# A change to a kernel

A Trainium2 kernel in Tile. Each change is traced through the code before it is run; then its result is given, and at the end why.

## The reference

~~~python
import jax
import jax.numpy as jnp
from jax import lax
import numpy as np
D_MODEL = 1024
BATCH = 1
SEQ = 512
DEPTH = 1
GRID_W = 64
HEAD_DIM = 64
NA_HEADS = 8
NA_WIN_H = 8
NA_WIN_W = 16
GQA_HEADS = 8
GQA_KV_HEADS = 2
Q_BLOCK = 128
ROPE_THETA = 10000.0
PEER_HEADS = 8
PEER_NKEYS = 128
PEER_EXPERTS = PEER_NKEYS * PEER_NKEYS
PEER_QDIM = 256
PEER_HALF = PEER_QDIM // 2
PEER_TOPK = 16
PEER_CHUNK = 128
EPS = 1e-6
NA_WIDTH = NA_HEADS * HEAD_DIM
GQA_Q_WIDTH = GQA_HEADS * HEAD_DIM
GQA_KV_WIDTH = GQA_KV_HEADS * HEAD_DIM
IN_SPLITS = (NA_WIDTH, NA_WIDTH, NA_WIDTH, GQA_Q_WIDTH, GQA_KV_WIDTH, GQA_KV_WIDTH, D_MODEL, D_MODEL)
IN_WIDTH = sum(IN_SPLITS)
IN_SPLIT_POINTS = tuple(int(p) for p in np.cumsum(IN_SPLITS)[:-1])
kernel_name = "hybrid_natten_gqa_peer_encoder"
def rmsnorm(x, g):
    xf = x.astype(jnp.float32)
    y = xf * lax.rsqrt(jnp.mean(xf * xf, axis=-1, keepdims=True) + EPS)
    return (y * g.astype(jnp.float32)).astype(x.dtype)
def neighbourhood_attention(q, k, v, rpb):
    b, s, h, dh = q.shape
    rows = s // GRID_W
    kh = min(NA_WIN_H, rows)
    q = q.reshape(b, rows, GRID_W, h, dh)
    k = k.reshape(b, rows, GRID_W, h, dh)
    v = v.reshape(b, rows, GRID_W, h, dh)
    r = jnp.arange(rows)
    row_start = jnp.clip(r - kh // 2, 0, rows - kh)
    key_rows = row_start[:, None] + jnp.arange(kh)[None, :]
    k_g = k[:, key_rows]
    v_g = v[:, key_rows]
    c = jnp.arange(GRID_W)
    col_start = jnp.clip(c - NA_WIN_W // 2, 0, GRID_W - NA_WIN_W)
    in_win = (c[None, :] >= col_start[:, None]) & (c[None, :] < col_start[:, None] + NA_WIN_W)
    dr = key_rows - r[:, None] + (NA_WIN_H - 1)
    dc = jnp.clip(c[None, :] - c[:, None], -(NA_WIN_W - 1), NA_WIN_W - 1) + (NA_WIN_W - 1)
    bias = rpb[:, dr[:, None, :, None], dc[None, :, None, :]].astype(jnp.float32)
    scores = jnp.einsum("brqhd,brkwhd->bhrqkw", q, k_g).astype(jnp.float32) * (dh ** -0.5) + bias[None]
    scores = jnp.where(in_win[:, None, :], scores, -jnp.inf)
    probs = jax.nn.softmax(scores.reshape(b, h, rows, GRID_W, kh * GRID_W), axis=-1)
    probs = probs.reshape(b, h, rows, GRID_W, kh, GRID_W).astype(v.dtype)
    out = jnp.einsum("bhrqkw,brkwhd->brqhd", probs, v_g)
    return out.reshape(b, s, h * dh)
def _rotate(x, ang):
    half = x.shape[-1] // 2
    x1, x2 = x[..., :half], x[..., half:]
    cos = jnp.cos(ang)[None, :, None, :]
    sin = jnp.sin(ang)[None, :, None, :]
    return jnp.concatenate([x1 * cos - x2 * sin, x2 * cos + x1 * sin], axis=-1)
def axial_rope(x):
    b, s, h, dh = x.shape
    sec = dh // 2
    nf = sec // 2
    t = jnp.arange(s)
    inv = ROPE_THETA ** (-jnp.arange(nf, dtype=jnp.float32) / nf)
    ang_r = (t // GRID_W).astype(jnp.float32)[:, None] * inv[None, :]
    ang_c = (t % GRID_W).astype(jnp.float32)[:, None] * inv[None, :]
    xf = x.astype(jnp.float32)
    out = jnp.concatenate([_rotate(xf[..., :sec], ang_r), _rotate(xf[..., sec:], ang_c)], axis=-1)
    return out.astype(x.dtype)
def gqa_attention(q, k, v):
    b, s, h, dh = q.shape
    hkv = k.shape[2]
    grp = h // hkv
    nblk = s // Q_BLOCK
    qb = q.reshape(b, nblk, Q_BLOCK, hkv, grp, dh).transpose(1, 0, 2, 3, 4, 5)
    scale = dh ** -0.5
    def block(qblk):
        sc = jnp.einsum("bqngd,bknd->bngqk", qblk, k).astype(jnp.float32) * scale
        p = jax.nn.softmax(sc, axis=-1).astype(v.dtype)
        return jnp.einsum("bngqk,bknd->bqngd", p, v)
    out = lax.map(block, qb)
    return out.transpose(1, 0, 2, 3, 4, 5).reshape(b, s, h * dh)
def peer(xn, w_q, sub_keys, u, v):
    b, s, d = xn.shape
    t = b * s
    xt = xn.reshape(t, d)
    q = (xt @ w_q).reshape(t, PEER_HEADS, 2, PEER_HALF)
    sc = jnp.einsum("thpc,hpnc->thpn", q, sub_keys).astype(jnp.float32)
    top_s, top_i = lax.top_k(sc, PEER_TOPK)
    cand_s = (top_s[:, :, 0, :, None] + top_s[:, :, 1, None, :]).reshape(t, PEER_HEADS, PEER_TOPK * PEER_TOPK)
    cand_i = (top_i[:, :, 0, :, None] * PEER_NKEYS + top_i[:, :, 1, None, :]).reshape(t, PEER_HEADS, PEER_TOPK * PEER_TOPK)
    best_s, best_pos = lax.top_k(cand_s, PEER_TOPK)
    idx = jnp.take_along_axis(cand_i, best_pos, axis=-1)
    gate = jax.nn.softmax(best_s, axis=-1)
    nchunk = t // PEER_CHUNK
    x_c = xt.reshape(nchunk, PEER_CHUNK, d)
    i_c = idx.reshape(nchunk, PEER_CHUNK, PEER_HEADS * PEER_TOPK)
    g_c = gate.reshape(nchunk, PEER_CHUNK, PEER_HEADS * PEER_TOPK)
    def chunk(args):
        xc, ic, gc = args
        uc = u[ic]
        act = jnp.einsum("cd,ced->ce", xc, uc).astype(jnp.float32)
        hid = (jax.nn.gelu(act, approximate=False) * gc).astype(xc.dtype)
        return jnp.einsum("ce,ced->cd", hid, v[ic])
    out = lax.map(chunk, (x_c, i_c, g_c))
    return out.reshape(b, s, d)
def setup_inputs(seed: int = 0) -> dict:
    key = jax.random.key(seed)
    ks = jax.random.split(key, 16)
    f32 = jnp.float32
    nrm = lambda k, shape, scale: jax.random.normal(k, shape, f32) * scale
    return {
        "x": nrm(ks[0], (BATCH, SEQ, D_MODEL), 1.0),
        "norm1_g": 1.0 + nrm(ks[1], (DEPTH, D_MODEL), 0.1),
        "w_in": nrm(ks[2], (DEPTH, D_MODEL, IN_WIDTH), D_MODEL ** -0.5),
        "na_rpb": nrm(ks[3], (DEPTH, NA_HEADS, 2 * NA_WIN_H - 1, 2 * NA_WIN_W - 1), 0.5),
        "gqa_q_norm_g": 1.0 + nrm(ks[4], (DEPTH, HEAD_DIM), 0.1),
        "gqa_k_norm_g": 1.0 + nrm(ks[5], (DEPTH, HEAD_DIM), 0.1),
        "w_proj_a": nrm(ks[6], (DEPTH, NA_WIDTH, D_MODEL), NA_WIDTH ** -0.5),
        "w_proj_b": nrm(ks[7], (DEPTH, GQA_Q_WIDTH, D_MODEL), GQA_Q_WIDTH ** -0.5),
        "w_out": nrm(ks[8], (DEPTH, D_MODEL, D_MODEL), D_MODEL ** -0.5),
        "norm2_g": 1.0 + nrm(ks[9], (DEPTH, D_MODEL), 0.1),
        "peer_w_q": nrm(ks[10], (DEPTH, D_MODEL, PEER_HEADS * PEER_QDIM), D_MODEL ** -0.5),
        "peer_sub_keys": nrm(ks[11], (DEPTH, PEER_HEADS, 2, PEER_NKEYS, PEER_HALF), PEER_HALF ** -0.5),
        "peer_u": nrm(ks[12], (DEPTH, PEER_EXPERTS, D_MODEL), D_MODEL ** -0.5),
        "peer_v": nrm(ks[13], (DEPTH, PEER_EXPERTS, D_MODEL), PEER_HEADS ** -0.5),
        "norm_f_g": 1.0 + nrm(ks[14], (D_MODEL,), 0.1),
    }
def reference(x, norm1_g, w_in, na_rpb, gqa_q_norm_g, gqa_k_norm_g, w_proj_a, w_proj_b, w_out,
              norm2_g, peer_w_q, peer_sub_keys, peer_u, peer_v, norm_f_g):
    b, s, _ = x.shape
    for l in range(DEPTH):
        h = rmsnorm(x, norm1_g[l])
        proj = h @ w_in[l]
        qa, ka, va, qb, kb, vb, ga, gb = jnp.split(proj, IN_SPLIT_POINTS, axis=-1)
        ya = neighbourhood_attention(
            qa.reshape(b, s, NA_HEADS, HEAD_DIM),
            ka.reshape(b, s, NA_HEADS, HEAD_DIM),
            va.reshape(b, s, NA_HEADS, HEAD_DIM),
            na_rpb[l])
        qh = axial_rope(rmsnorm(qb.reshape(b, s, GQA_HEADS, HEAD_DIM), gqa_q_norm_g[l]))
        kh = axial_rope(rmsnorm(kb.reshape(b, s, GQA_KV_HEADS, HEAD_DIM), gqa_k_norm_g[l]))
        yb = gqa_attention(qh, kh, vb.reshape(b, s, GQA_KV_HEADS, HEAD_DIM))
        merged = jax.nn.sigmoid(ga) * (ya @ w_proj_a[l]) + jax.nn.sigmoid(gb) * (yb @ w_proj_b[l])
        x = x + merged @ w_out[l]
        x = x + peer(rmsnorm(x, norm2_g[l]), peer_w_q[l], peer_sub_keys[l], peer_u[l], peer_v[l])
    return rmsnorm(x, norm_f_g)
_drawn_inputs = setup_inputs
def setup_inputs(seed=0):
    import zlib
    import numpy as np
    out = dict(_drawn_inputs(seed))
    spreads = {}
    factors = {'gqa_q_norm_g': 4.656, 'gqa_k_norm_g': 4.395}
    for name, (base, spread) in spreads.items():
        noise = np.random.default_rng([zlib.crc32(name.encode()), seed]).standard_normal(out[name].shape)
        drawn = base * np.exp(spread * noise) if base else spread * noise
        out[name] = jnp.asarray(drawn.astype(out[name].dtype))
    for name, factor in factors.items():
        out[name] = (out[name] * factor).astype(out[name].dtype)
    return out
~~~

## The kernel

This version passes the check below. Parts that the changes do not touch are left out, as marked.

~~~python
from contextlib import ExitStack
import numpy as np
import concourse.bass as bass
import concourse.bacc as bacc
import concourse.tile as tile
from concourse import mybir
from concourse.masks import make_identity
from concourse._compat import with_exitstack
F32 = mybir.dt.float32
F32R = mybir.dt.float32r
I32 = mybir.dt.int32
U32 = mybir.dt.uint32
# ... lines 13 to 15 left out
AX = mybir.AxisListType
PSUM = bass.MemoryType.PSUM
DRAM = bass.MemoryType.DRAM
P = 128
S = 512
D = 1024
NT = 4
KD = 8
H = 8
DH = 64
NK = 128
TOPK = 16
EPS = 1e-6
# ... lines 29 to 36 stand in the diff
CAND = ((0, 16), (16, 8), (24, 5), (29, 4), (33, 3))
NCAND = 50
@with_exitstack
def tile_block(ctx, tc, x, out, g1, g2, gfr, gq, gk, w_in, w_a, w_b, w_o, w_q,
               rpb, keys, u_rows, u_blk, v_blk, rope_c, rope_s, mask, iota):
# ... lines 42 to 44 left out
    vec = nc.vector
    pool = nc.gpsimd
    const = ctx.enter_context(tc.tile_pool(name="const", bufs=1))
    wp = ctx.enter_context(tc.tile_pool(name="wp", bufs=4))
    xp = ctx.enter_context(tc.tile_pool(name="xp", bufs=1))
# ... lines 50 to 70 stand in the diff
        act(hi, src, AF.Copy, scale=scale)
        if isinstance(scale, float) and scale == 1.0:
            vec.tensor_tensor(out=lo, in0=src, in1=hi.bitcast(F32), op=ALU.subtract)
        else:
            vec.scalar_tensor_tensor(out=lo, in0=src, scalar=scale, in1=hi.bitcast(F32),
                                     op0=ALU.mult, op1=ALU.subtract)
    def acc3(ps, pairs, pin=False):
# ... lines 78 to 84 left out
    def rstd_of(ss, n, width, p, dst=None):
        m = p.tile([P, n], F32, name="ms")
        vec.tensor_scalar(out=m, in0=ss, scalar1=1.0 / width, scalar2=EPS, op0=ALU.mult, op1=ALU.add)
        r = p.tile([P, n], F32, name="rstd") if dst is None else dst
        t = p.tile([P, n], F32, name="rt")
        act(r, m, AF.Sqrt)
        vec.reciprocal(out=r, in_=r)
        vec.tensor_tensor(out=t, in0=r, in1=r, op=ALU.mult)
        vec.tensor_tensor(out=t, in0=t, in1=m, op=ALU.mult)
        vec.tensor_scalar(out=t, in0=t, scalar1=-0.5, scalar2=1.5, op0=ALU.mult, op1=ALU.add)
        vec.tensor_tensor(out=r, in0=r, in1=t, op=ALU.mult)
        return r
    dp = ctx.enter_context(tc.tile_pool(name="dp", bufs=1, space=DRAM))
    bdram = dp.tile([H, P, 512], F32, name="bdram")
    gdram = dp.tile([P, TD // CH, P * CH], F32, name="gdram")
    def rstd_int(ss, shape, width, p, tag):
        m = p.tile(shape, F32, name="rm" + tag)
        vec.tensor_scalar(out=m, in0=ss, scalar1=1.0 / width, scalar2=EPS, op0=ALU.mult, op1=ALU.add)
        r = p.tile(shape, F32, name="rr" + tag)
        t = p.tile(shape, F32, name="rt" + tag)
        vec.tensor_copy(out=t, in_=m.bitcast(I32))
        vec.tensor_scalar(out=r.bitcast(I32), in0=t, scalar1=-0.5, scalar2=1597463007.0,
                          op0=ALU.mult, op1=ALU.add)
        vec.tensor_scalar(out=m, in0=m, scalar1=-0.5, scalar2=None, op0=ALU.mult)
        for _ in range(4):
            vec.tensor_tensor(out=t, in0=r, in1=r, op=ALU.mult)
            vec.tensor_tensor(out=t, in0=t, in1=m, op=ALU.mult)
            vec.scalar_tensor_tensor(out=r, in0=t, scalar=1.5, in1=r, op0=ALU.add, op1=ALU.mult)
        return r
    x_t = xp.tile([P, NT, D], F32, name="x_t")
    nc.sync.dma_start(x_t[:, 0], x[0:P])
# ... lines 116 to 128 stand in the diff
            for k in range(4):
                nc.tensor.transpose(ps[:, k * P:(k + 1) * P],
                                    src[:, (kk * 4 + k) * P:(kk * 4 + k + 1) * P], ident)
            sl = (slice(None), slice(kk * 4, kk * 4 + 4), slice(tt * P, (tt + 1) * P))
            split(xh[sl], xl[sl], ps.rearrange("p (k t) -> p k t", k=4))
    def proj_T(piece, eng=pool):
        hi, lo = load_split(piece, eng)
        ps = psm.tile([P, S], F32, name="ps_mm")
# ... lines 137 to 144 stand in the diff
            for k in range(KD):
                hi, lo = pieces[k // 4]
                sl = slice((k % 4) * 256, (k % 4 + 1) * 256)
                lh, ll = lhs(k, tt)
# ... lines 149 to 154 stand in the diff
    with ExitStack() as pa:
# ... lines 156 to 199 stand in the diff
            g5 = g.rearrange("p (s h f) -> p s h f", s=2, h=2)
            for hf in range(2):
                for sec in range(2):
                    o = sec * 32 + hf * 16
# ... lines 204 to 217 left out
        def stack_T(stk, dst, tt):
            ps = psa.tile([P, S], F32, name="ps_t")
            for j in range(4):
                nc.tensor.transpose(ps[:, j * P:(j + 1) * P], stk[:, j].bitcast(F32), ident)
            for j in range(4):
# ... lines 223 to 281 stand in the diff
                lhs = qs[h % 4][:, qt * P:(qt + 1) * P]
                mm(ps, lhs, kkh[kv], start=True, stop=False)
                mm(ps, lhs, kkl[kv], start=False, stop=True)
                nm = sm.tile([P, 1], F32, name="nm")
# ... lines 286 to 292 stand in the diff
                vec.reciprocal(out=ri, in_=sm_)
                vec.tensor_scalar(out=pr_, in0=pr_, scalar1=ri, scalar2=None, op0=ALU.mult)
                pt = psa.tile([P, S], F32, name="ps_t")
                for kt in range(NT):
                    nc.tensor.transpose(pt[:, kt * P:(kt + 1) * P], pr_[:, kt * P:(kt + 1) * P], ident)
                split(pth[:, :, q2 * P:(q2 + 1) * P], ptl[:, :, q2 * P:(q2 + 1) * P],
                      pt.rearrange("p (k q) -> p k q", k=NT))
            po = psa.tile([P, S], F32, name="ps_o")
            for kt in range(NT):
# ... lines 302 to 318 stand in the diff
                    pool.tensor_tensor(
                        out=bias[:, hh, kd].rearrange("p (r c) -> p r c", r=8),
                        in0=bv[:, :, off:off + 32],
                        in1=msk[:, kd].rearrange("p (r c) -> p r c", r=8), op=ALU.add)
# ... lines 323 to 341 left out
            for qt in range(NT):
                ws = WSTART[qt]
                ps = psa.tile([P, S], F32, name="ps_s")
                for hh in range(2):
                    lhs = qS[hh][:, qt * P:(qt + 1) * P]
# ... lines 347 to 353 stand in the diff
                    vec.tensor_tensor_reduce(
                        out=sb[:, hh * 256:(hh + 1) * 256].rearrange("p (c r) -> p c r", r=8),
                        in0=ps[:, hh * 256:(hh + 1) * 256].rearrange("p (c r) -> p c r", r=8),
                        in1=bias[:, hh, KIND[qt]].rearrange("p (r c) -> p c r", r=8),
                        scale=1.0, scalar=-3.0e38, op0=ALU.add, op1=ALU.max,
                        accum_out=mx[:, hh:hh + 1])
                vec.tensor_scalar(out=nm, in0=mx, scalar1=-1.0, scalar2=None, op0=ALU.mult)
                for hh in range(2):
                    act(sb[:, hh * 256:(hh + 1) * 256], sb[:, hh * 256:(hh + 1) * 256], AF.Exp,
                        bias=nm[:, hh:hh + 1], accum_out=sums[:, qt, hh:hh + 1])
# ... lines 364 to 370 stand in the diff
                    vec.tensor_copy(out=pts, in_=pt)
                for hh in range(2):
                    for kt in range(2):
# ... lines 374 to 377 left out
                        else:
                            v = vs[:, qt - 1 + kt]
                        hc = (2 * c + hh) * DH
                        mm(po[:, qt * P + hh * DH:qt * P + (hh + 1) * DH],
                           pts[:, (hh * 2 + kt) * P:(hh * 2 + kt + 1) * P], v[:, hc:hc + DH],
# ... lines 383 to 389 stand in the diff
            for tt in range(NT):
# ... lines 391 to 443 stand in the diff
                               wt[1][:, base + k * P:base + (k + 1) * P], y[k][0], y[k][1])
                              for k in range(4)])
# ... lines 446 to 454 stand in the diff
                return mer[k][0][:, tt * P:(tt + 1) * P], mer[k][1][:, tt * P:(tt + 1) * P]
            def emit_x(tt, ps, blk=blk):
                xs = x_t[:, tt, blk * 256:(blk + 1) * 256]
# ... lines 458 to 464 stand in the diff
            r = rstd_of(st, 1, D, sm, rs3 if tt == ND else None)
            xn = pm.tile([P, D], F32, name="xn")
# ... lines 467 to 473 stand in the diff
    codeV = gp.tile([P, P], I32, name="codeV")
    gateG = gp.tile([P, P], F32, name="gateG")
    gelu_bl = []
    def layer1(j, keep, eng, pin=False):
        uh, ul = load_split(u_blk[j], eng)
        ps = psm.tile([P, S], F32, name="ps_mm")
        acc3(ps[:, :TD], [(uh[:, k * P:(k + 1) * P], ul[:, k * P:(k + 1) * P],
                           xh[:, k, :TD], xl[:, k, :TD]) for k in range(KD)], pin)
# ... lines 482 to 493 stand in the diff
        vec.tensor_copy(out=iox, in_=iota_t[:, :NCAND].unsqueeze(2).broadcast_to([P, NCAND, TOPK]))
        def topk(vals, idx, src, w):
            vec.max(out=vals[:, 0:8], in_=src)
            vec.max_index(out=idx[:, 0:8], in_max=vals[:, 0:8], in_values=src)
# ... lines 498 to 512 left out
        def scores(h):
# ... lines 514 to 522 left out
            for t2 in range(2):
                ps = psb.tile([P, S], F32, name="ps_s", bufs=4)
                for z in range(4):
                    tt, half = t2 * 2 + z // 2, z % 2
# ... lines 527 to 531 left out
        def select(sc, n, bvs, cds):
# ... lines 533 to 550 left out
            for z in range(n):
                eq = sp.tile([P, NCAND, TOPK], BF16, name="eq")
                vec.tensor_tensor(out=eq, in0=iox, in1=bf[:, z].unsqueeze(1).broadcast_to([P, NCAND, TOPK]),
                                  op=ALU.is_equal)
                eqc = sp.tile([P, NCAND, TOPK], F32, name="eqc")
                pool.tensor_tensor(out=eqc, in0=eq,
# ... lines 557 to 579 stand in the diff
                if nbl[0] < NB:
                    gelu_bl.append(layer1(nbl[0], blp, eng, pin))
                    nbl[0] += 1
        for h in range(H):
            sc = scores(h)
            select(sc, NT, lambda z: bv[:, z, h], lambda z: codes[:, z, h])
# ... lines 586 to 613 stand in the diff
                t = ch * CH + t4 * 4
                pk = ijg[t // P]
                c = t % P
                oi = stp.tile([P, 4, P], F32, name="oh_i")
                oj = stp.tile([P, 4, P], F32, name="oh_j")
                bc = lambda z: ijb[t // P][:, z, c:c + 4]
# ... lines 620 to 632 stand in the diff
                    bj = stp.tile([P, P, 4], BF16, name="bh_j")
                    vec.tensor_tensor(out=bj, in0=io4, in1=bc(1).unsqueeze(1).broadcast_to([P, P, 4]),
                                      op=ALU.is_equal)
                    act(oj, bj.rearrange("p i t -> p t i"), AF.Copy)
                ps = psb.tile([P, S], F32, name="ps_s", bufs=4)
                for z in range(4):
                    mm(ps[:, z * P:(z + 1) * P], oi[:, z], oj[:, z], start=True, stop=True)
# ... lines 640 to 658 stand in the diff
    yg = gp.tile([P, D], F32, name="yg")
# ... lines 660 to 670 stand in the diff
        hh = dq.tile([P, TD], F32R, name="hh")
        hl = dq.tile([P, TD], F32R, name="hl")
# ... lines 673 to 679 stand in the diff
            for st_, mv in ((hh, vh), (hh, vl), (hl, vh)):
                for hf in range(2):
                    mm(accs[tt][hf], st_[:, ts_], mv[:, hf * S:(hf + 1) * S],
                       start=j == 0 and st_ is hh and mv is vh,
# ... lines 684 to 686 left out
    def gather_u(p):
# ... lines 688 to 692 left out
        vec.scalar_tensor_tensor(out=jk, in0=t, scalar=1.0, in1=xg, op0=ALU.mult, op1=ALU.mult,
                                 accum_out=actg[:, p:p + 1])
# ... lines 695 to 699 left out
        vec.scalar_tensor_tensor(out=yg, in0=t, scalar=hidg[:, p:p + 1], in1=yg, op0=ALU.mult, op1=ALU.add)
    def act_g(b):
        sl = slice(b * 16, (b + 1) * 16)
        act(hidg[:, sl], actg[:, sl], AF.Gelu)
        vec.tensor_tensor(out=hidg[:, sl], in0=hidg[:, sl], in1=gateG[:, sl], op=ALU.mult)
# ... lines 705 to 723 left out
                pv += 1
    while pv < P:
# ... lines 726 to 747 stand in the diff
    inv = (np.float32(10000.0) ** (-np.arange(16, dtype=np.float32) / np.float32(16))).astype(np.float32)
    ar = r.astype(np.float32)[:, None] * inv[None]
# ... lines 750 to 753 left out
    mask = np.zeros((P, 3, 8, 32), np.float32)
    for kd, qt in ((0, 1), (1, 0), (2, 3)):
        qc = qt * 16 + np.arange(P) // 8
        kc = WSTART[qt] // 8 + np.arange(32)
        st = np.clip(qc - 8, 0, 48)
# ... lines 759 to 768 left out
def _arrays(x, norm1_g, w_in, na_rpb, gqa_q_norm_g, gqa_k_norm_g, w_proj_a, w_proj_b, w_out,
# ... lines 770 to 778 left out
    qa, ka, va, qb, kb, vb, ga, gb = np.split(w, np.cumsum([512, 512, 512, 512, 128, 128, 1024])[:], axis=1)
# ... lines 780 to 782 left out
    for nm, w in (("w_a", w_proj_a), ("w_b", w_proj_b)):
# ... lines 784 to 786 left out
    rp = np.asarray(na_rpb)[0]
# ... lines 788 to 812 left out
~~~

## The check

Each version is built for the chip and then run in the instruction-level simulator with its race detector on. The run must end, and the outputs must be finite and agree with the reference within bounds. A version can fail by a data race, a semaphore race, a deadlock, NaN or inf, wrong values, a read of memory that it has not written, or a refusal by the build. The simulator fills memory that was never written with NaN and refuses most reads of bytes that still belong to an earlier tile. Tile gives a tile its slot at its first write; tiles of one tag take their slots in the order in which the code first writes them, while other ready work may be reordered; a deadlock over slots is found when the kernel is built.

## Change 1, to the kernel above

~~~diff
--- before.py
+++ after.py
@@ -29,8 +29,7 @@
 ND = 3
 TD = ND * P
 NB = 22
-NE = 5
-CH = 16
+CH = 32
 NEG = -1.0e30
 WSTART = (0, 64, 192, 256)
 KIND = (1, 0, 0, 2)
@@ -50,21 +49,22 @@
     psm = ctx.enter_context(tc.tile_pool(name="psm", bufs=2, space=PSUM))
     ident = const.tile([P, P], F32, name="ident")
     make_identity(nc, ident)
+    warm = const.tile([P, 1], F32, name="warm")
+    vec.memset(warm, 1.0)
+    act(warm, warm, AF.Sqrt)
     iota_t = const.tile([P, P], F32, name="iota_t")
     gbuf = const.tile([P, D], F32, name="gbuf")
     def bcast(v, n):
         return bass.AP(tensor=v.tensor, offset=v.offset, ap=[[0, P], [1, n]])
-    wm = [None]
-    def load_split(src, eng=pool, tag=None):
-        raw = wp.tile([P, D], F32, name="raw", bufs=3)
+    def load_split(src, eng=pool, rawp=None):
+        if rawp is None:
+            raw = wp.tile([P, D], F32, name="raw", bufs=3)
+        else:
+            raw = rawp.tile([P, D], F32, name="raw2")
         nc.sync.dma_start(raw, src)
-        if tag:
-            hi = wm[0].tile([P, D], F32R, name="mhi")
-            lo = wm[0].tile([P, D], F32R, name="mlo")
-        else:
-            hi = wp.tile([P, D], F32R, name="whi")
-            lo = wp.tile([P, D], F32R, name="wlo")
+        hi = wp.tile([P, D], F32R, name="whi")
         act(hi, raw, AF.Copy)
+        lo = wp.tile([P, D], F32R, name="wlo")
         eng.tensor_tensor(out=lo, in0=raw, in1=hi.bitcast(F32), op=ALU.subtract)
         return hi, lo
     def split(hi, lo, src, scale=1.0):
@@ -116,13 +116,14 @@
     nc.scalar.dma_start(gbuf, bcast(g1, D))
     for tt in range(1, NT):
         nc.sync.dma_start(x_t[:, tt], x[tt * P:(tt + 1) * P])
+    xh = xp.tile([P, KD, S], F32R, name="xh")
+    xl = xp.tile([P, KD, S], F32R, name="xl")
+    kv_w = [load_split(w_in[28], vec), load_split(w_in[29], pool)]
     nc.sync.dma_start(iota_t, iota)
     for cq in range(16):
-        pool.dma_start(out=bdram[:, cq * 8:(cq + 1) * 8, :496],
-                       in_=bass.AP(tensor=rpb.tensor, offset=rpb.offset + 1 + cq,
-                                   ap=[[960, H], [64, 8], [1, 496]]))
-    xh = xp.tile([P, KD, S], F32R, name="xh")
-    xl = xp.tile([P, KD, S], F32R, name="xl")
+        nc.sync.dma_start(out=bdram[:, cq * 8:(cq + 1) * 8, :496],
+                          in_=bass.AP(tensor=rpb.tensor, offset=rpb.offset + 1 + cq,
+                                      ap=[[960, H], [64, 8], [1, 496]]))
     def to_T(src, tt, pst):
         for kk in range(2):
             ps = pst.tile([P, S], F32, name="ps_t")
@@ -137,8 +138,7 @@
         acc3(ps, [(hi[:, k * P:(k + 1) * P], lo[:, k * P:(k + 1) * P], xh[:, k], xl[:, k])
                   for k in range(KD)])
         return ps
-    def proj_N(piece0, piece1, lhs, emit, engs=(pool, pool)):
-        pieces = [load_split(piece0, engs[0]), load_split(piece1, engs[1])]
+    def proj_N(pieces, lhs, emit):
         for tt in range(NT):
             ps = psm.tile([P, S], F32, name="ps_mm")
             pairs = []
@@ -149,6 +149,8 @@
                 pairs.append((lh, ll, hi[:, sl], lo[:, sl]))
             acc3(ps[:, :256], pairs)
             emit(tt, ps[:, :256])
+    def pair(w, i):
+        return [load_split(w[i], vec), load_split(w[i + 1], pool)]
     def x_lhs(k, tt):
         return xh[:, k, tt * P:(tt + 1) * P], xl[:, k, tt * P:(tt + 1) * P]
     rs3 = const.tile([P, 1], F32, name="rs3")
@@ -156,44 +158,38 @@
         psa = pa.enter_context(tc.tile_pool(name="psa", bufs=2, space=PSUM))
         sm = pa.enter_context(tc.tile_pool(name="sm", bufs=4))
         yv = x_t.rearrange("p a (b s) -> p (a b) s", b=2)
-        ep = pa.enter_context(tc.tile_pool(name="ep", bufs=NE))
-        sq0 = wp.tile([P, D], F32, name="raw", bufs=3)
         for tt in range(NT):
             ss = sm.tile([P, 1], F32, name="ss1")
-            act(sq0, x_t[:, tt], AF.Square, accum_out=ss)
+            act(xl[:, 2 * tt:2 * tt + 2].rearrange("p a b -> p (a b)"), x_t[:, tt], AF.Square, accum_out=ss)
             rs = rstd_of(ss, 1, D, sm)
             vec.scalar_tensor_tensor(out=x_t[:, tt], in0=x_t[:, tt], scalar=rs, in1=gbuf,
                                      op0=ALU.mult, op1=ALU.mult)
             to_T(x_t[:, tt], tt, psa)
         nc.sync.dma_start(gbuf, bcast(g2, D))
-        pt_ = pa.enter_context(ExitStack())
-        c2 = pt_.enter_context(tc.tile_pool(name="c2", bufs=15))
-        vap = pt_.enter_context(tc.tile_pool(name="vap", bufs=1))
-        rp = pt_.enter_context(tc.tile_pool(name="rp", bufs=1))
-        pw = pt_.enter_context(tc.tile_pool(name="pw", bufs=2))
-        def t2k(dt):
-            t = c2.tile([P, S], F32, name="c2t")
-            return t.bitcast(dt) if dt != F32 else t
-        va = vap.tile([P, NT, S], F32, name="va")
-        vs = vap.tile([P, NT - 1, S], F32, name="vs")
-        vb = vap.tile([P, NT, 2, P], F32R, name="vb")
-        msk = vap.tile([P, 3, 256], F32, name="msk")
-        nc.sync.dma_start(msk, mask)
-        kkh = [t2k(F32R) for _ in range(2)]
-        kkl = [t2k(F32R) for _ in range(2)]
-        trig = pw.tile([P, S], F32, name="prob", bufs=3)
+        pg_ = pa.enter_context(ExitStack())
+        gqp = pg_.enter_context(tc.tile_pool(name="gqp", bufs=1, side="right"))
+        pn_ = pa.enter_context(ExitStack())
+        nap = pn_.enter_context(tc.tile_pool(name="nap", bufs=1))
+        vb = gqp.tile([P, NT, 2, P], F32R, name="vb")
+        kkh = [gqp.tile([P, S], F32R, name="kkh%d" % i) for i in range(2)]
+        kkl = [gqp.tile([P, S], F32R, name="kkl%d" % i) for i in range(2)]
+        va = nap.tile([P, NT, S], F32, name="va")
+        vs = nap.tile([P, NT - 1, S], F32, name="vs")
+        msk = nap.tile([P, 3, 256], F32, name="msk")
+        trig = gqp.tile([P, S], F32, name="prob", bufs=3)
         cs = trig[:, :256].rearrange("p (t d) -> p t d", t=NT)
         sn = trig[:, 256:].rearrange("p (t d) -> p t d", t=NT)
         nc.sync.dma_start(cs, rope_c)
         nc.sync.dma_start(sn, rope_s)
-        gqt = rp.tile([P, DH], F32, name="gqt")
+        gqt = gqp.tile([P, DH], F32, name="gqt")
         nc.sync.dma_start(gqt, bcast(gq, DH))
-        gkt = rp.tile([P, DH], F32, name="gkt")
+        gkt = gqp.tile([P, DH], F32, name="gkt")
         nc.sync.dma_start(gkt, bcast(gk, DH))
+        nc.sync.dma_start(msk, mask)
         tab = {}
         for nm, g, sc in (("q", gqt, 0.125), ("k", gkt, 1.0)):
-            gc = rp.tile([P, NT, DH], F32, name="gc_" + nm)
-            gs = rp.tile([P, NT, DH], F32, name="gs_" + nm)
+            gc = gqp.tile([P, NT, DH], F32, name="gc_" + nm)
+            gs = gqp.tile([P, NT, DH], F32, name="gs_" + nm)
             vec.scalar_tensor_tensor(out=gc, in0=cs, scalar=sc,
                                      in1=g.unsqueeze(1).broadcast_to([P, NT, DH]),
                                      op0=ALU.mult, op1=ALU.mult)
@@ -223,59 +219,59 @@
                 act(dst[j][:, tt * P:(tt + 1) * P], ps[:, j * P:(j + 1) * P], AF.Copy)
         h3 = lambda t, n: t.rearrange("p (h d) -> p h d", h=n)
         ssk = sm.tile([P, NT, 2], F32, name="ssk")
-        kraw = pw.tile([P, S], F32, name="npt")
+        kraw = gqp.tile([P, S], F32, name="prob", bufs=3)
         def emit_kv(tt, ps):
-            sq = rp.tile([P, 256], F32, name="t2")
+            sq = gqp.tile([P, 256], F32, name="t2")
             act(kraw[:, tt * P:(tt + 1) * P], ps[:, :P], AF.Copy)
             vec.tensor_tensor(out=sq[:, :P], in0=kraw[:, tt * P:(tt + 1) * P],
                               in1=kraw[:, tt * P:(tt + 1) * P], op=ALU.mult)
             vec.tensor_reduce(out=ssk[:, tt], in_=h3(sq[:, :P], 2), axis=AX.X, op=ALU.add)
             split(vb[:, tt, :, :DH], vb[:, tt, :, DH:], h3(ps[:, P:], 2))
-        proj_N(w_in[28], w_in[29], x_lhs, emit_kv, (vec, pool))
+        proj_N(kv_w, x_lhs, emit_kv)
         def finish_k():
             rk = rstd_int(ssk, [P, NT, 2], DH, sm, "k")
             k8 = h3(kraw, NT * 2)
             vec.tensor_tensor(out=k8, in0=k8, in1=rk.rearrange("p t h -> p (t h)").unsqueeze(2).broadcast_to([P, NT * 2, DH]),
                               op=ALU.mult)
             for tt in range(NT):
-                t1 = rp.tile([P, 256], F32, name="t1")
-                t2 = rp.tile([P, 256], F32, name="t2")
+                t1 = gqp.tile([P, 256], F32, name="t1")
+                t2 = gqp.tile([P, 256], F32, name="t2")
                 kr = h3(t1[:, :P], 2)
                 rope(kr, h3(t2[:, :P], 2), k8[:, tt * 2:tt * 2 + 2], 2, tab["k"][0][:, tt], tab["k"][1][:, tt])
-                kst = rp.tile([P, 4, 2, DH], F32R, name="qst")
+                kst = gqp.tile([P, 4, 2, DH], F32R, name="qst")
                 for z in range(2):
                     act(kst[:, 0:2, z], kr, AF.Copy)
                     vec.tensor_tensor(out=kst[:, 2:4, z], in0=kr, in1=kst[:, 0:2, 0].bitcast(F32),
                                       op=ALU.subtract)
                 stack_T(kst.rearrange("p a b d -> p a (b d)"), kkh + kkl, tt)
         def q_block(blk):
-            qs = [t2k(F32R) for _ in range(4)]
+            qs = [gqp.tile([P, S], F32R, name="qs", bufs=7) for _ in range(4)]
             ssq = sm.tile([P, NT, 4], F32, name="ssq")
             def emit_q(tt, ps):
-                sq = rp.tile([P, 256], F32, name="t2")
+                sq = gqp.tile([P, 256], F32, name="t2")
                 act(sq, ps, AF.Square)
                 vec.tensor_reduce(out=ssq[:, tt], in_=h3(sq, 4), axis=AX.X, op=ALU.add)
-                t1 = rp.tile([P, 256], F32, name="t1")
-                t2 = rp.tile([P, 256], F32, name="t2")
+                t1 = gqp.tile([P, 256], F32, name="t1")
+                t2 = gqp.tile([P, 256], F32, name="t2")
                 qr = h3(t1, 4)
                 rope(qr, h3(t2, 4), h3(ps, 4), 4, tab["q"][0][:, tt], tab["q"][1][:, tt])
-                qst = rp.tile([P, 4, 2, DH], F32R, name="qst")
+                qst = gqp.tile([P, 4, 2, DH], F32R, name="qst")
                 split(qst[:, :, 0], qst[:, :, 1], qr)
                 stack_T(qst.rearrange("p a b d -> p a (b d)"), qs, tt)
-            proj_N(w_in[24 + 2 * blk], w_in[25 + 2 * blk], x_lhs, emit_q, (vec, pool))
+            proj_N(pair(w_in, 24 + 2 * blk), x_lhs, emit_q)
             return qs, rstd_int(ssq, [P, NT, 4], DH, sm, "q")
         def v_block(blk):
             def emit_va(tt, ps):
                 act(va[:, tt, blk * 256:(blk + 1) * 256], ps, AF.Copy)
-            proj_N(w_in[30 + 2 * blk], w_in[31 + 2 * blk], x_lhs, emit_va, (vec, pool))
+            proj_N(pair(w_in, 30 + 2 * blk), x_lhs, emit_va)
         def v_shift():
             for s in range(NT - 1):
                 nc.sync.dma_start(vs[0:64, s], va[64:128, s])
                 nc.sync.dma_start(vs[64:128, s], va[0:64, s + 1])
         def gqa(qs, rq, h, half, yT):
             kv = h // 4
-            pth = pw.tile([P, NT, 256], F32R, name="pth")
-            ptl = pw.tile([P, NT, 256], F32R, name="ptl")
+            pth = gqp.tile([P, NT, 256], F32R, name="pth", bufs=2)
+            ptl = gqp.tile([P, NT, 256], F32R, name="ptl", bufs=2)
             for q2 in range(2):
                 qt = half * 2 + q2
                 ps = psa.tile([P, S], F32, name="ps_s")
@@ -286,7 +282,7 @@
                 rqs = rq[:, qt, h % 4:h % 4 + 1]
                 vec.tensor_reduce(out=nm, in_=ps, axis=AX.X, op=ALU.max, negate=True)
                 vec.tensor_tensor(out=nm, in0=nm, in1=rqs, op=ALU.mult)
-                pr_ = pw.tile([P, S], F32, name="prob", bufs=3)
+                pr_ = gqp.tile([P, S], F32, name="prob", bufs=3)
                 sm_ = sm.tile([P, 1], F32, name="sums")
                 act(pr_, ps, AF.Exp, bias=nm, scale=rqs, accum_out=sm_)
                 ri = sm.tile([P, 1], F32, name="ri")
@@ -302,17 +298,17 @@
                 mm(po[:, :256], vb[:, kt, kv], pth[:, kt], start=kt == 0, stop=False)
                 mm(po[:, :256], vb[:, kt, kv], ptl[:, kt], start=False, stop=kt == NT - 1)
             a = (h % 2) * 64
-            tmp = pw.tile([P, 256], F32, name="otmp")
+            tmp = gqp.tile([P, 256], F32, name="otmp", bufs=2)
             act(tmp[a:a + 64], po[64 - a:128 - a, :256], AF.Copy)
             vec.tensor_tensor(out=yT[a:a + 64, half * 256:(half + 1) * 256],
                               in0=po[a:a + 64, :256], in1=tmp[a:a + 64], op=ALU.add)
         def natten(c):
-            qS = [t2k(F32R) for _ in range(2)]
-            kh = [t2k(F32R) for _ in range(2)]
-            kl = [t2k(F32R) for _ in range(2)]
-            bias = pw.tile([P, 2, 3, 256], F32, name="bias", bufs=1)
+            qS = [nap.tile([P, S], F32R, name="nqk", bufs=8) for _ in range(2)]
+            kh = [nap.tile([P, S], F32R, name="nqk", bufs=8) for _ in range(2)]
+            kl = [nap.tile([P, S], F32R, name="nqk", bufs=8) for _ in range(2)]
+            bias = nap.tile([P, 2, 3, 256], F32, name="bias", bufs=1)
             for hh in range(2):
-                braw = pw.tile([P, 8, 48], F32, name="braw", bufs=1)
+                braw = nap.tile([P, 8, 48], F32, name="braw", bufs=1)
                 nc.sync.dma_start(braw, bdram[2 * c + hh].rearrange("q (r c) -> q r c", r=8)[:, :, :48])
                 bv = braw[:, ::-1, ::-1]
                 for kd, off in ((0, 8), (1, 16), (2, 0)):
@@ -347,7 +343,7 @@
                     o = ps[:, hh * 256:(hh + 1) * 256]
                     mm(o, lhs, kh[hh][:, ws:ws + 256], start=True, stop=False)
                     mm(o, lhs, kl[hh][:, ws:ws + 256], start=False, stop=True)
-                sb = pw.tile([P, S], F32, name="prob", bufs=3)
+                sb = gqp.tile([P, S], F32, name="prob", bufs=3)
                 mx = sm.tile([P, 2], F32, name="nmx")
                 nm = sm.tile([P, 2], F32, name="nnm")
                 for hh in range(2):
@@ -364,7 +360,7 @@
                 pt = psa.tile([P, S], F32, name="ps_t")
                 for j in range(4):
                     nc.tensor.transpose(pt[:, j * P:(j + 1) * P], sb[:, j * P:(j + 1) * P], ident)
-                pts = pw.tile([P, S], F32, name="npt")
+                pts = nap.tile([P, S], F32, name="npt", bufs=2)
                 if qt % 2:
                     act(pts, pt, AF.Copy)
                 else:
@@ -383,7 +379,7 @@
                            start=kt == 0, stop=kt == 1)
             ri = sm.tile([P, NT, 2], F32, name="nri")
             vec.reciprocal(out=ri, in_=sums)
-            yn = pw.tile([P, NT, 2, DH], F32, name="yn", bufs=1)
+            yn = nap.tile([P, NT, 2, DH], F32, name="yn", bufs=1)
             vec.tensor_tensor(out=yn, in0=po.rearrange("p (t h d) -> p t h d", t=NT, h=2),
                               in1=ri.unsqueeze(3).broadcast_to([P, NT, 2, DH]), op=ALU.mult)
             pt = psa.tile([P, S], F32, name="ps_t")
@@ -391,53 +387,53 @@
                 nc.tensor.transpose(pt[:, tt * P:(tt + 1) * P],
                                     yn[:, tt].rearrange("p h d -> p (h d)"), ident)
             act(yv[:, c], pt, AF.Copy)
+        for blk in range(2):
+            v_block(blk)
+        v_shift()
+        natten(0)
+        finish_k()
+        natten(1)
+        qr0 = q_block(0)
+        natten(2)
+        natten(3)
+        pn_.close()
+        ys = pa.enter_context(tc.tile_pool(name="ys", bufs=8, reuse_waits="tile"))
+        ep = pa.enter_context(tc.tile_pool(name="ep", bufs=16, reuse_waits="tile"))
         gate_e = {}
         def gate_proj(gi, c):
             ps = proj_T(w_in[8 + gi * 8 + c])
             e = ep.tile([P, S], F32, name="esig")
             act(e, ps, AF.Copy)
             gate_e[gi, c] = e
-        qs, rq = q_block(0)
-        finish_k()
-        for blk in range(2):
-            v_block(blk)
-        v_shift()
-        for c in range(4):
-            natten(c)
-            if c == 2:
-                qs, rq = q_block(1)
-            for h in (2 * c, 2 * c + 1):
-                for half in range(2):
-                    gqa(qs, rq, h, half, yv[:, 4 + c])
-        for z in range(NE):
-            gate_proj(z % 2, z // 2)
-        pt_.close()
-        c3 = pa.enter_context(tc.tile_pool(name="c3", bufs=32))
-        pm = pa.enter_context(tc.tile_pool(name="pm", bufs=2))
-        wm[0] = pa.enter_context(tc.tile_pool(name="wm", bufs=3))
-        def hilo():
-            hi = c3.tile([P, S], F32R, name="c3t")
-            lo = c3.tile([P, S], F32R, name="c3t")
+        def hilo(p, src):
+            hi = p.tile([P, S], F32R, name="c3t")
+            lo = p.tile([P, S], F32R, name="c3t")
+            split(hi, lo, src)
             return hi, lo
-        ya, yb = [], []
-        for c in range(8):
-            hi, lo = hilo()
-            split(hi, lo, yv[:, c])
-            (ya if c < 4 else yb).append((hi, lo))
+        ya = [hilo(ys, yv[:, c]) for c in range(4)]
+        for h in range(8):
+            if h == 2:
+                qr1 = q_block(1)
+            for half in range(2):
+                gqa(*(qr0 if h < 4 else qr1), h, half, yv[:, 4 + h // 2])
+            gate_proj(0, h)
+            gate_proj(1, h)
+        pg_.close()
+        c3 = pa.enter_context(tc.tile_pool(name="c3", bufs=24, reuse_waits="tile"))
+        pm = pa.enter_context(tc.tile_pool(name="pm", bufs=2, reuse_waits="tile"))
+        yb = [hilo(c3, yv[:, 4 + c]) for c in range(4)]
         for tt in range(NT):
             nc.sync.dma_start(x_t[:, tt], x[tt * P:(tt + 1) * P])
         mer = []
         for c2_ in range(4):
-            wa = load_split(w_a[c2_], pool, "m")
-            wb = load_split(w_b[c2_], pool, "m")
+            wa = load_split(w_a[c2_], vec)
+            wb = load_split(w_b[c2_], pool)
             for cc in range(2):
                 c = c2_ * 2 + cc
                 m = []
                 for gi, (wt, y) in enumerate(((wa, ya), (wb, yb))):
-                    if (gi, c) not in gate_e:
-                        gate_proj(gi, c)
                     e = gate_e[gi, c]
-                    act(e, e, AF.Sigmoid)
+                    tc.keep_in_program_order(act(e, e, AF.Sigmoid))
                     pp = psa.tile([P, S], F32, name="ps_o")
                     base = cc * 512
                     acc3(pp, [(wt[0][:, base + k * P:base + (k + 1) * P],
@@ -446,9 +442,7 @@
                     vec.tensor_tensor(out=e, in0=e, in1=pp, op=ALU.mult)
                     m.append(e)
                 vec.tensor_tensor(out=m[0], in0=m[0], in1=m[1], op=ALU.add)
-                hi, lo = hilo()
-                split(hi, lo, m[0])
-                mer.append((hi, lo))
+                mer.append(hilo(c3, m[0]))
         ss2 = sm.tile([P, NT, 4], F32, name="ss2")
         for blk in range(4):
             def m_lhs(k, tt):
@@ -458,7 +452,7 @@
                 vec.tensor_tensor(out=xs, in0=xs, in1=ps, op=ALU.add)
                 sq = pm.tile([P, 256], F32, name="otmp", bufs=1)
                 act(sq, xs, AF.Square, accum_out=ss2[:, tt, blk:blk + 1])
-            proj_N(w_o[2 * blk], w_o[2 * blk + 1], m_lhs, emit_x, (vec, pool))
+            proj_N(pair(w_o, 2 * blk), m_lhs, emit_x)
         for tt in range(NT):
             st = sm.tile([P, 1], F32, name="ss1")
             vec.tensor_reduce(out=st, in_=ss2[:, tt], axis=AX.X, op=ALU.add)
@@ -467,7 +461,7 @@
             vec.scalar_tensor_tensor(out=xn, in0=x_t[:, tt], scalar=r, in1=gbuf,
                                      op0=ALU.mult, op1=ALU.mult)
             to_T(xn, tt, psa)
-    gp = ctx.enter_context(tc.tile_pool(name="gp", bufs=1))
+    gp = ctx.enter_context(tc.tile_pool(name="gp", bufs=1, reuse_waits="tile"))
     xg = gp.tile([P, D], F32, name="xg")
     vec.scalar_tensor_tensor(out=xg, in0=x_t[:, ND], scalar=rs3, in1=gbuf, op0=ALU.mult, op1=ALU.mult)
     codeU = gp.tile([P, P], I32, name="codeU")
@@ -482,12 +476,12 @@
         ge = keep.tile([P, TD], F32, name="ge")
         act(ge, ps[:, :TD], AF.Gelu)
         return ge
-    blp = ctx.enter_context(tc.tile_pool(name="blp", bufs=NB))
+    blp = ctx.enter_context(tc.tile_pool(name="blp", bufs=NB, reuse_waits="tile"))
     with ExitStack() as pb:
-        psb = pb.enter_context(tc.tile_pool(name="psb", bufs=2, space=PSUM))
-        s1p = pb.enter_context(tc.tile_pool(name="s1p", bufs=1))
+        psb = pb.enter_context(tc.tile_pool(name="psb", bufs=2, space=PSUM, reuse_waits="tile"))
+        s1p = pb.enter_context(tc.tile_pool(name="s1p", bufs=1, reuse_waits="tile"))
         pq = pb.enter_context(ExitStack())
-        sp = pq.enter_context(tc.tile_pool(name="sp", bufs=2))
+        sp = pq.enter_context(tc.tile_pool(name="sp", bufs=2, reuse_waits="tile"))
         bv = s1p.tile([P, NT, H, TOPK], F32, name="bv")
         codes = s1p.tile([P, NT, H, TOPK], F32, name="codes")
         iox = s1p.tile([P, NCAND, TOPK], BF16, name="iox")
@@ -557,23 +551,6 @@
                                    in1=ccode[:, z].unsqueeze(2).broadcast_to([P, NCAND, TOPK]),
                                    op=ALU.mult)
                 vec.tensor_reduce(out=cds(z), in_=eqc.rearrange("p n k -> p k n"), axis=AX.X, op=ALU.add)
-        def gates(tt, dst):
-            g = dst.rearrange("p (h k) -> p h k", h=H)
-            vec.tensor_tensor(out=g, in0=bv[:, tt], in1=bv[:, tt, :, 0:1].broadcast_to([P, H, TOPK]),
-                              op=ALU.subtract)
-            act(dst, dst, AF.Exp)
-            s = s1p.tile([P, H], F32, name="gsum", bufs=2)
-            vec.tensor_reduce(out=s, in_=g, axis=AX.X, op=ALU.add)
-            vec.reciprocal(out=s, in_=s)
-            vec.tensor_tensor(out=g, in0=g, in1=s.unsqueeze(2).broadcast_to([P, H, TOPK]), op=ALU.mult)
-        def codes_of(tt):
-            ci = s1p.tile([P, P], I32, name="ci", bufs=1)
-            vec.tensor_copy(out=ci, in_=codes[:, tt].rearrange("p h k -> p (h k)"))
-            ii = s1p.tile([P, P], I32, name="ii", bufs=1)
-            vec.tensor_scalar(out=ii, in0=ci, scalar1=7, scalar2=None, op0=ALU.logical_shift_right)
-            jj = s1p.tile([P, P], I32, name="jj", bufs=1)
-            vec.tensor_scalar(out=jj, in0=ci, scalar1=127, scalar2=None, op0=ALU.bitwise_and)
-            return ci, ii, jj
         nbl = [0]
         def backlog(n, eng=vec, pin=False):
             for _ in range(n):
@@ -586,28 +563,44 @@
             if h:
                 backlog(1, pool)
         backlog(5, pool)
-        pq.close()
+        gt = s1p.tile([P, NT, P], F32, name="gt")
+        g4 = gt.rearrange("p t (h k) -> p (t h) k", k=TOPK)
+        b4 = bv.rearrange("p t h k -> p (t h) k")
+        vec.tensor_tensor(out=g4, in0=b4, in1=b4[:, :, 0:1].broadcast_to([P, NT * H, TOPK]), op=ALU.subtract)
+        act(gt, gt, AF.Exp)
+        gsum = sp.tile([P, NT * H], F32, name="gsum", bufs=1)
+        vec.tensor_reduce(out=gsum, in_=g4, axis=AX.X, op=ALU.add)
+        vec.reciprocal(out=gsum, in_=gsum)
+        vec.tensor_tensor(out=g4, in0=g4, in1=gsum.unsqueeze(2).broadcast_to([P, NT * H, TOPK]), op=ALU.mult)
+        ci = sp.tile([P, NT, P], I32, name="ci", bufs=1)
+        ii = sp.tile([P, NT, P], I32, name="ii", bufs=1)
+        jj = sp.tile([P, NT, P], I32, name="jj", bufs=1)
+        fi = sp.tile([P, ND, P], F32, name="fi", bufs=1)
+        fj = sp.tile([P, ND, P], F32, name="fj", bufs=1)
+        vec.tensor_copy(out=ci, in_=codes.rearrange("p t h k -> p t (h k)"))
+        vec.tensor_scalar(out=ii, in0=ci, scalar1=7, scalar2=None, op0=ALU.logical_shift_right)
+        vec.tensor_scalar(out=jj, in0=ci, scalar1=127, scalar2=None, op0=ALU.bitwise_and)
+        vec.tensor_copy(out=fi, in_=ii[:, :ND])
+        vec.tensor_copy(out=fj, in_=jj[:, :ND])
         ijg, ijb = [], []
-        io4 = s1p.tile([P, P, 4], BF16, name="io4")
-        vec.tensor_copy(out=io4, in_=iota_t.unsqueeze(2).broadcast_to([P, P, 4]))
         for tt in range(ND):
-            gt = s1p.tile([P, P], F32, name="gt", bufs=2)
-            gates(tt, gt)
-            ci, ii, jj = codes_of(tt)
-            fi = s1p.tile([P, P], F32, name="fi", bufs=1)
-            vec.tensor_copy(out=fi, in_=ii)
-            fj = s1p.tile([P, P], F32, name="fj", bufs=1)
-            vec.tensor_copy(out=fj, in_=jj)
             ps = psb.tile([P, S], F32, name="ps_t")
-            for z, src in enumerate((fi, fj, gt)):
+            for z, src in enumerate((fi[:, tt], fj[:, tt], gt[:, tt])):
                 nc.tensor.transpose(ps[:, z * P:(z + 1) * P], src, ident)
+            pb_ = s1p.tile([P, 2, P], BF16, name="pkb", bufs=3)
+            vec.tensor_copy(out=pb_, in_=ps[:, :2 * P].rearrange("p (z t) -> p z t", z=2))
+            ijb.append(pb_)
             pk = s1p.tile([P, P], F32, name="pk", bufs=3)
             vec.tensor_copy(out=pk, in_=ps[:, 2 * P:3 * P])
             ijg.append(pk)
-            pb_ = s1p.tile([P, 2, P], BF16, name="pkb", bufs=3)
-            vec.tensor_copy(out=pb_, in_=ps[:, :2 * P].rearrange("p (z t) -> p z t", z=2))
-            ijb.append(pb_)
-        stp = pb.enter_context(tc.tile_pool(name="stp", bufs=3))
+        vec.tensor_copy(out=codeU, in_=ci[:, ND])
+        vec.tensor_copy(out=gateG, in_=gt[:, ND])
+        vec.tensor_scalar(out=jj[:, ND], in0=jj[:, ND], scalar1=7, scalar2=None, op0=ALU.logical_shift_left)
+        vec.tensor_tensor(out=codeV, in0=ii[:, ND], in1=jj[:, ND], op=ALU.add)
+        pq.close()
+        io4 = s1p.tile([P, P, 4], BF16, name="io4")
+        vec.tensor_copy(out=io4, in_=iota_t.unsqueeze(2).broadcast_to([P, P, 4]))
+        stp = pb.enter_context(tc.tile_pool(name="stp", bufs=3, reuse_waits="tile"))
         for ch in range(TD // CH):
             stg = stp.tile([P, P, CH], F32, name="stg", bufs=2)
             for t4 in range(CH // 4):
@@ -620,13 +613,13 @@
                 bi = stp.tile([P, P, 4], BF16, name="bh_i")
                 vec.tensor_tensor(out=bi, in0=io4, in1=bc(0).unsqueeze(1).broadcast_to([P, P, 4]),
                                   op=ALU.is_equal)
-                if t4 % 4 == 3:
+                if t4 == 7:
                     for z in range(4):
                         act(oi[:, z], bi[:, :, z], AF.Copy, scale=pk[:, c + z:c + z + 1])
                 else:
                     pool.tensor_tensor(out=oi, in0=bi.rearrange("p i t -> p t i"),
                                        in1=pk[:, c:c + 4].unsqueeze(2).broadcast_to([P, 4, P]), op=ALU.mult)
-                if t4 % 2:
+                if t4 % 3:
                     vec.tensor_tensor(out=oj, in0=iota_t.unsqueeze(1).broadcast_to([P, 4, P]),
                                       in1=bc(1).unsqueeze(2).broadcast_to([P, 4, P]), op=ALU.is_equal)
                 else:
@@ -640,19 +633,14 @@
                 act(stg[:, :, t4 * 4:t4 * 4 + 4].rearrange("p j t -> p t j"),
                     ps.rearrange("p (t j) -> p t j", t=4), AF.Copy)
             nc.sync.dma_start(gdram[:, ch], stg.rearrange("p j t -> p (j t)"))
-            if ch % 4 == 3:
+            if ch % 2:
                 backlog(1)
-        gates(ND, gateG)
-        ci, ii, jj = codes_of(ND)
-        vec.tensor_copy(out=codeU, in_=ci)
-        vec.tensor_scalar(out=jj, in0=jj, scalar1=7, scalar2=None, op0=ALU.logical_shift_left)
-        vec.tensor_tensor(out=codeV, in0=ii, in1=jj, op=ALU.add)
         backlog(NB, vec, True)
-    psd = ctx.enter_context(tc.tile_pool(name="psd", bufs=1, space=PSUM))
+    psd = ctx.enter_context(tc.tile_pool(name="psd", bufs=1, space=PSUM, reuse_waits="tile"))
     pd = ctx.enter_context(ExitStack())
-    gq_ = pd.enter_context(tc.tile_pool(name="gq_", bufs=2))
-    dq = pd.enter_context(tc.tile_pool(name="dq", bufs=2))
-    gat = pd.enter_context(tc.tile_pool(name="gat", bufs=3))
+    gq_ = pd.enter_context(tc.tile_pool(name="gq_", bufs=2, reuse_waits="tile"))
+    dq = pd.enter_context(tc.tile_pool(name="dq", bufs=2, reuse_waits="tile"))
+    gat = pd.enter_context(tc.tile_pool(name="gat", bufs=3, reuse_waits="tile"))
     accs = [[psd.tile([P, S], F32, name="acc%d%d" % (tt, hf)) for hf in range(2)] for tt in range(ND)]
     actg = gp.tile([P, P], F32, name="actg")
     hidg = gp.tile([P, P], F32, name="hidg")
@@ -660,11 +648,11 @@
     vec.tensor_copy(out=yg, in_=x_t[:, ND])
     gtile = [None]
     def hidden(j, ge):
-        if j % 8 == 0:
-            g = gq_.tile([P, TD // CH, 8 * CH], F32, name="gtl")
-            nc.sync.dma_start(g, gdram[:, :, j * CH:(j + 8) * CH])
+        if j % 4 == 0:
+            g = gq_.tile([P, TD // CH, 4 * CH], F32, name="gtl", bufs=3)
+            nc.sync.dma_start(g, gdram[:, :, j * CH:(j + 4) * CH])
             gtile[0] = g
-        gj = gtile[0][:, :, (j % 8) * CH:(j % 8 + 1) * CH]
+        gj = gtile[0][:, :, (j % 4) * CH:(j % 4 + 1) * CH]
         hd = dq.tile([P, TD], F32, name="hd")
         vec.tensor_tensor(out=hd.rearrange("p (c t) -> p c t", t=CH),
                           in0=ge.rearrange("p (c t) -> p c t", t=CH), in1=gj, op=ALU.mult)
@@ -673,7 +661,7 @@
         split(hh, hl, hd)
         return hh, hl
     def layer2(j, hid):
-        vh, vl = load_split(v_blk[j])
+        vh, vl = load_split(v_blk[j], pool, dq)
         hh, hl = hid
         for tt in range(ND):
             ts_ = slice(tt * P, (tt + 1) * P)
@@ -726,22 +714,25 @@
         gather_v(pv)
         pv += 1
     pd.close()
-    fin = ctx.enter_context(tc.tile_pool(name="fin", bufs=2))
+    fin = ctx.enter_context(tc.tile_pool(name="fin", bufs=3, reuse_waits="tile"))
     nc.sync.dma_start(gbuf, bcast(gfr, D))
-    for tt in range(NT):
-        if tt < ND:
-            y = fin.tile([P, D], F32, name="fy")
-            for hf in range(2):
-                vec.tensor_tensor(out=y[:, hf * S:(hf + 1) * S], in0=x_t[:, tt, hf * S:(hf + 1) * S],
-                                  in1=accs[tt][hf], op=ALU.add)
-        else:
-            y = yg
-        o = fin.tile([P, D], F32, name="fo")
-        s = fin.tile([P, 1], F32, name="fs")
-        act(o, y, AF.Square, accum_out=s)
-        r = rstd_of(s, 1, D, fin)
-        vec.scalar_tensor_tensor(out=o, in0=y, scalar=r, in1=gbuf, op0=ALU.mult, op1=ALU.mult)
-        nc.sync.dma_start(out[tt * P:(tt + 1) * P], o)
+    for tt in (3, 0, 1, 2):
+        y = yg if tt == ND else fin.tile([P, D], F32, name="fy")
+        o = fin.tile([P, D], F32, name="fo", bufs=4)
+        s = fin.tile([P, 2], F32, name="fs")
+        st = fin.tile([P, 1], F32, name="ft")
+        for hf in range(2):
+            sl = slice(hf * S, (hf + 1) * S)
+            if tt < ND:
+                vec.tensor_tensor(out=y[:, sl], in0=x_t[:, tt, sl], in1=accs[tt][hf], op=ALU.add)
+            act(o[:, sl], y[:, sl], AF.Square, accum_out=s[:, hf:hf + 1])
+        vec.tensor_tensor(out=st, in0=s[:, 0:1], in1=s[:, 1:2], op=ALU.add)
+        r = rstd_of(st, 1, D, fin)
+        for hf in range(2):
+            sl = slice(hf * S, (hf + 1) * S)
+            vec.scalar_tensor_tensor(out=o[:, sl], in0=y[:, sl], scalar=r, in1=gbuf[:, sl],
+                                     op0=ALU.mult, op1=ALU.mult)
+            nc.sync.dma_start(out[tt * P:(tt + 1) * P, sl], o[:, sl])
 def _consts():
     t = np.arange(S)
     r, c = t % 8, t // 8
~~~

### Trace

1. Hunks in diff order.
 - `NE` goes; `CH` 16 → 32.
 - A `warm` tile is added; `load_split` loses the `wm` path and gains `rawp` (tag `raw2`).
 - `xh`, `xl`, `kv_w` move earlier; the `bdram` fills move from `pool` to `nc.sync`.
 - `proj_N` takes loaded pieces; `pair` is new.
 - The first norm's Square writes into `xl` instead of a `raw` tile.
 - Pools `c2`, `vap`, `rp`, `pw` become `gqp` (right side) and `nap`; tags `qs` (7), `nqk` (8), `prob` (3, now also `kraw`).
 - Phase order: v, natten, q, then gqa with the gates; `ys`, `ep` (16), `c3` (24), `pm`.
 - Gates and codes are computed for all four token tiles at once; the scatter uses 32-token chunks.
 - `hidden` reads four blocks per `gtl`; `layer2` uses `dq` for raw data; the final norm is split in halves, order 3, 0, 1, 2.

2. `CH = 32`. `TD // CH` is 384/32 = 12 and `gdram` is [128, 12, 4096]. Chunk 0 with `t4` 0..7 covers tokens 0..31; chunk 4 starts at 128, so `ijg[1]` with `c` = 0; chunk 11 ends at 383. No group of four crosses a 128 boundary. `stg` is 128·32·4 = 16384 bytes, two of them. In `hidden`, j = 0 reads columns 0:128, j = 5 uses 32:64 of the tile loaded at j = 4, and j = 127 uses 96:128 of the tile for 124. Layout j-then-t agrees with the store `"p j t -> p (j t)"`. Closed.

3. `warm` is written by `vec.memset` before the Sqrt reads it. `load_split` writes `raw` or `raw2` by DMA before `act(hi, raw, ...)`, and `lo` follows. The `bdram` DMA is a plain fp32 DRAM copy without a cast, legal on the SP queue: the Trainium skill's DMA page ties only cast and accumulate to GpSimd. Its dims are [8, 8, 496] on both sides. Closed.

4. The first norm. The new line is `act(xl[:, 2 * tt:2 * tt + 2].rearrange("p a b -> p (a b)"), x_t[:, tt], AF.Square, accum_out=ss)`. `xl` is [128, 8, 512], so the slice is 2·512 = 1024 elements, matching D. Shape and engine are legal. The same loop body ends with `to_T(x_t[:, tt], tt, psa)`, which executes `split(xh[sl], xl[sl], ...)` with `sl = (slice(None), slice(kk * 4, kk * 4 + 4), slice(tt * P, (tt + 1) * P))`. Question: do these two regions of `xl` overlap across iterations in a harmful order?
 - tt = 0: Square fills k = 0,1, columns 0:512. `to_T` then writes all k = 0..7, columns 0:128, with real low parts.
 - tt = 1: Square fills k = 2,3, columns 0:512. That includes columns 0:128, which hold the low parts of token tile 0. `to_T` rewrites only columns 128:256.
 - tt = 2: Square fills k = 4,5, all columns, destroying columns 0:256. `to_T` rewrites 256:384.
 - tt = 3: Square fills k = 6,7, destroying columns 0:384. `to_T` rewrites 384:512.
 Final state: k = 0,1 are right; k = 2,3 hold squares of x tile 1 in columns 0:128; k = 4,5 hold squares of tile 2 in 0:256; k = 6,7 hold squares of tile 3 in 0:384.

5. Can scheduling rescue this? Tile orders overlapping writes by program order, so the Square of tt = 1 waits for the split of tt = 0 (WAW). That removes a race and makes the overwrite certain. Can anything rewrite `xl` before it is read? The next write of `xl` is `to_T(xn, tt, psa)` after `w_o`, while `proj_N(kv_w, x_lhs, emit_kv)`, `pair(w_in, ...)` and `proj_T` all read it through `x_lhs` or `xl[:, k]`. Nothing restores it.

6. Size of the error. `acc3` is left out, but its name and its four operands per pair put `xl` in the product sum as the correction term. A true low part is a rounding residue; the squares average about 1. For a token in tile 0, 768 of the 1024 features get a spurious x² term. With `w_in` of spread 1/32, the added spread is about sqrt(768·3/1024) = 1.5 against a signal of about 1. Tiles 1 and 2 get 512 and 256 bad features. Q, K, V and gates are all wrong for tokens 0..383, and tokens of tile 3 attend to them. All values stay finite.

7. Does the build refuse first? SBUF of the attention phase, in bytes per partition. `gqp`: vb 4096, kkh/kkl 8192, prob 6144, gqt/gkt 512, four tables 4096, t1/t2 2048, qst 2048, qs 14336, pth/ptl 16384, otmp 2048 = 59904. `nap`: va 8192, vs 6144, msk 3072, nqk 16384, bias 6144, braw 1536, npt 4096, yn 2048 = 47616. Sum 107520. Replacing `nap` by ys 16384 and ep 32768 gives 109056. The passing code's pools there were c2 30720, vap 21504, rp 8704, pw 38400, ep 10240 = 109568. The new peak is 512 bytes lower, against one small `warm` tile, with `wp`, `xp` and `gbuf` unchanged. It fits.

8. Other phases. Merge: ys 16384, ep 32768, c3 49152, pm 8192 + 1024 = 107520, below the same mark. Scatter: stp 32768 plus 12288 for oi/oj and 6144 for bh, s1p about 11.9 KB, blp 33792, gp about 10.5 KiB, on a base of about 97 KiB: about 202 KiB of the 208 KiB usable. PSUM: psm 2 + psa three tags of 2 = 8 banks; psd 6 + 2 = 8. `reuse_waits`, `side` and `keep_in_program_order` are builder options whose definitions are not printed, so no fault can be shown from them.

9. Slots. `qs` with 7: the eighth tile reuses `qs[0]` of block 0, whose reads end at h = 0, before `q_block(1)` at h == 2. `nqk`: 6 per natten out of 8, earlier ones released in program order. `prob` with 3: `kraw` stays live through `natten(0)` until `finish_k`; `sb` for four trips needs the other two slots. `trig` is released after `tab`, so trips alternate over two slots, since allocation is from the free pool. `c3`: 8 for `yb` plus 16 for `mer` = 24. `ep`: 16 gates for 16 slots. `ys`: 8. No cycle shows.

10. Later hunks. `gt`, `ci`, `ii`, `jj` are written over all four tiles before use; `codeU`, `codeV`, `gateG` copy from index ND before `pq.close()`. `ps_t` columns 0:256 go to `pkb` and 256:384 to `pk`. `io4` is written before the `bh_i` comparisons. In the final norm, both halves of `s` are written before they are summed, and `o` is rewritten by the scaled product after its Square use. These close.

11. Weighing. The only fault found is in step 4. Tile's own ordering makes it certain on every schedule, and it is finite and large. An unseen builder refusal or slot cycle remains possible but has no line behind it. Forecast: the build and simulation end, and the outputs disagree with the reference.

Verdict before the run: it gives wrong values (chance of passing: 4 in 100).

### Result

The version gave wrong values.

~~~text
output 0 (1, 512, 1024): relative error 7.822e-01 (under 2e-2 is asked for); farthest at (0, 262, 374): 2.7879786491394043 for -1.8439011573791504
~~~

## Trying a fix

Step 4 found this fault. Output 0's relative error 7.822e-01 follows from Squares overwriting finished low parts in `xl`. The farthest token, 262, is row 52 in the kernel's token order and so lies in tile 0, whose features k = 2..7 hold the squares of tiles 1 to 3. Every Square must precede the first `to_T`; two loops supply that.

~~~diff
--- before.py
+++ after.py
@@ -159,8 +159,11 @@
         sm = pa.enter_context(tc.tile_pool(name="sm", bufs=4))
         yv = x_t.rearrange("p a (b s) -> p (a b) s", b=2)
+        sst = []
         for tt in range(NT):
             ss = sm.tile([P, 1], F32, name="ss1")
             act(xl[:, 2 * tt:2 * tt + 2].rearrange("p a b -> p (a b)"), x_t[:, tt], AF.Square, accum_out=ss)
-            rs = rstd_of(ss, 1, D, sm)
+            sst.append(ss)
+        for tt in range(NT):
+            rs = rstd_of(sst[tt], 1, D, sm)
             vec.scalar_tensor_tensor(out=x_t[:, tt], in0=x_t[:, tt], scalar=rs, in1=gbuf,
                                      op0=ALU.mult, op1=ALU.mult)
~~~

The four Squares fill disjoint pairs of k first. The four `to_T` calls then cover every k and column of `xl`, ordered after them, so no square survives. Four `ss1` tiles are live at once, exactly the 4 slots of `sm`, and no space is added. A later fault hidden by the large error remains possible, though steps 7 to 10 traced the other hunks without finding one. Chance of passing: 90 in 100.

The patched version passed the check.

The run confirms the cause: reordering alone restored the outputs (not run on a chip). The patch cures the fault and keeps `xl` as scratch. It also adds ordering: the two splits of the first `to_T` cover all eight k, so that call cannot finish before all four Squares, and hence all four `x_t` loads, are done. "Every Square must precede the first `to_T`" holds only with these slices of `xl` as scratch; a separate scratch tile would also do. No other printed place needs mending.

## Why change 1 failed

The deciding rule comes from the code: a scratch write must not cover live bytes. Before the change the discarded output went to `sq0`, a `raw` tile apart from `xl`. Tile keeps overlapping writes in program order, so the loss is ordered, not a race. A chip would be harmed too, because the printed instructions themselves compute the wrong values (not run on a chip).

The trace in hindsight. The forecast was right, by the true cause. Step 4 decided it by running all four trips, and step 5 showed that no write restores the lost low parts; the counts 768, 512 and 256 and the spread of 1.5 recompute.

Two details are false. Step 1 gives the phase order as "v, natten, q, then gqa", but `q_block(0)` stands between `natten(1)` and `natten(2)`, and `q_block(1)` inside the gqa loop; the verdict does not rest on it. Step 10 says "`codeU`, `codeV`, `gateG` copy from index ND". `codeV` is an add of `ii[:, ND]` and the shifted `jj[:, ND]`; the conclusion there stands.

Step 6 rested on the left-out `acc3`. Step 8 could not judge `reuse_waits` and the other unseen options, and step 9 leaned on free-pool allocation for `prob`. The failing run reached its outputs, so no build refusal or deadlock came first, and the patched version passed with those options and that slot use unchanged. Step 8 left the `raw2` growth in `dq` unsummed, which the runs also settle.

To carry over. When a discarded output is redirected into a persistent buffer, run the loop by hand and check whether a later trip's scratch region covers data that an earlier trip already stored there, especially when the two writes slice different axes.
